# A change to a kernel

A Trainium2 kernel in raw Bass. Each change is traced through the code before it is run; then its result is given, and at the end why.

## The inputs

From the reference program:

~~~python
D_MODEL = 1024
BATCH = 1
SEQ = 256
DEPTH = 2
D_FF = 2816
DN_HEADS = 4
DN_HEAD_DIM = 128
DN_KEY_DIM = DN_HEADS * DN_HEAD_DIM
DN_VAL_DIM = DN_HEADS * DN_HEAD_DIM
DN_CONV = 4
DN_CHUNK = 64
CV_CHANNELS = 512
CV_KERNEL = 31
MLA_HEADS = 4
MLA_Q_LORA = 384
MLA_KV_LORA = 256
MLA_NOPE = 128
MLA_ROPE = 64
MLA_V = 128
ATTN_BLOCK = 128
ROPE_THETA = 10000.0
N_BRANCHES = 3
DEEPNORM_ALPHA = (2 * DEPTH) ** 0.25
DEEPNORM_BETA = (8 * DEPTH) ** -0.25
NORM_EPS = 1e-5
IN_SIZES = (DN_KEY_DIM, DN_KEY_DIM, DN_VAL_DIM, DN_VAL_DIM, DN_HEADS, DN_HEADS,
            2 * CV_CHANNELS, MLA_Q_LORA, MLA_KV_LORA, MLA_ROPE, N_BRANCHES * D_MODEL)
D_IN = sum(IN_SIZES)
N_MIXERS = 2
CONV_WIDTH = 3
ATTN_GROUPS = ((128, 1), (512, 4), (2048, 16))
N_GROUPS = len(ATTN_GROUPS)
HEADS_PER_GROUP = 5
HEAD_DIM = 64
ATTN_WIDTH = N_GROUPS * HEADS_PER_GROUP * HEAD_DIM
N_EXPERTS = 8
TOP_K = 2
D_FF_EXPERT = 2816
RMS_EPS = 1e-6
N_EVEN = (DEPTH + 1) // 2
N_ODD = DEPTH // 2
def setup_inputs(seed=0):
    out = dict(first_inputs(seed))
    for name, value in second_inputs(seed + 1).items():
        if name != "x":
            out[name + "_2"] = value
    return out
def setup_inputs(seed=0):
    import zlib
    import numpy as np
    out = dict(_drawn_inputs(seed))
    spreads = {}
    factors = {'b_gate': 8.0,
     'dn_a_log': 2.888,
     'dn_norm_w': 18.223,
     'cv_glu_b': 7.794,
     'cv_dw_b': 6.033,
     'cv_ln_g': 8.0,
     'cv_ln_b': 8.0,
     'cv_b_pw2': 4.579,
     'mla_q_norm_w': 8.0,
     'mla_kv_norm_w': 8.0}
    for name, (base, spread) in spreads.items():
        noise = np.random.default_rng([zlib.crc32(name.encode()), seed]).standard_normal(out[name].shape)
        drawn = base * np.exp(spread * noise) if base else spread * noise
        out[name] = jnp.asarray(drawn.astype(out[name].dtype))
    for name, factor in factors.items():
        out[name] = (out[name] * factor).astype(out[name].dtype)
    return out
~~~

## The kernel

This version passes the check below. Parts that the changes do not touch are left out, as marked.

~~~python
from contextlib import ExitStack
import numpy as np
import concourse.bass as bass
from concourse import mybir
F32 = mybir.dt.float32
F32R = mybir.dt.float32r
I32 = mybir.dt.int32
ALU = mybir.AluOpType
ACT = mybir.ActivationFunctionType
AX = mybir.AxisListType
P = 128
SEQ, D, DEPTH = 256, 1024, 2
TT = SEQ // P
# ... lines 14 to 16 left out
FB = FSTEP // P
# ... lines 18 to 37 left out
ITEMS = 16
# ... lines 39 to 116 left out
def build(nc, a, out):
    with ExitStack() as ctx:
# ... lines 119 to 139 left out
        mod_sum = sb("mod_sum", [P, 3 * D])
        H = sb("H", [P, TT, D])
        ht_at = nc.sbuf_base
        HT = sb("HT", [P, KD, SEQ])
        ffn_tmp = sb("ffn_tmp", [P, 2 * FB * SEQ])
# ... lines 145 to 171 left out
        arena = sb("arena", [P, 21552])
# ... lines 173 to 179 left out
        banks = ctx.enter_context(nc.psum_tensor("banks", [P, 8, 512], F32))
        acc = banks[:, 0:4, :].rearrange("p (t n) c -> p t (n c)", t=TT)
        act_t = v3(ffn_tmp, FB * SEQ, FB, SEQ)
# ... lines 183 to 194 left out
        def expert_tile(name, rest=False):
            dims = expert_shape(name)
            if name == "d5":
                return v3(mod_rest if rest else mod_sum, 1024, *dims)
# ... lines 199 to 231 left out
        z_tok = v3(mod_sum, 2048, TT, HEADS * HD)
# ... lines 233 to 238 left out
        cv_acc = v3(ffn_tmp, 0, CB, SEQ)
        merged = v3(mod_sum, 0, KD, SEQ)
        branch = v3(ffn_tmp, 0, 2, SEQ)
# ... lines 242 to 271 left out
        a_t = v3(mod_sum, 0, 2, AW)
        a_t2 = v3(mod_unit, 0, 2, AW)
        diag = v3(mod_unit, 0, KD, P)
        experts_sum = v3(arena, 2048, TT, D)
# ... lines 276 to 279 left out
        item_hot, item_tmp = v3(mod_sum, 0, ITEMS, NE), v3(mod_sum, 128, ITEMS, NE)
        item_slot, item_gate = v3(mod_sum, 256, TT, ITEMS), v3(mod_sum, 288, TT, ITEMS)
        item_expert, item_pass = mod_sum[:, 320:336], mod_sum[:, 360:376]
        passes, first_item, end_item = mod_sum[:, 336:344], mod_sum[:, 344:352], mod_sum[:, 352:360]
        count_up = mod_sum[:, 384:512]
        token_rank = v3(mod_sum, 512, TT, NE)
        counts, more = mod_sum[:, 528:536], mod_sum[:, 536:544]
        plan = mod_sum[:, 544:544 + ITEMS + 1].bitcast(I32)
        gate_row = row_g
# ... lines 289 to 318 left out
        mod_summed, mod_col_done = sem("mod_summed"), sem("mod_col_done")
        panel_in = [sem("panel0_in"), sem("panel1_in")]
        norm_in, param_in = sem("norm_in"), sem("param_in")
        var_ready, std_ready, norm_done = sem("var_ready"), sem("std_ready"), sem("norm_done")
# ... lines 323 to 353 left out
        diag_ready, grow_done, grow_ready, conv_ready = sem("diag_ready"), sem("grow_done"), sem("grow_ready"), sem("conv_ready")
# ... lines 355 to 362 left out
        slots_taken, scattered, sum_done = sem("slots_taken"), sem("scattered"), sem("sum_done")
# ... lines 364 to 376 left out
        def expert_done(i, name, before=False):
            return i * E_LOADS + load_number(name) + 1 - (E_LOADS if before else 0)
        def expert_half(i, name, h, before=False):
# ... lines 380 to 409 left out
        def _(sp):
            def row(ap):
                return ap.to_broadcast([P, ap.shape[-1]])
            def columns(s):
                return slice(s * FSTEP, (s + 1) * FSTEP) if isinstance(s, int) else bass.ds(s * FSTEP, FSTEP)
# ... lines 415 to 420 left out
            def down_load(down, n, s):
                sp.wait_ge(down_low, n + s + 1)
                blocks = slice(s * FB, (s + 1) * FB) if isinstance(s, int) else bass.ds(s * FB, FB)
                sp.dma_start(down_w[:], down[:, blocks, :]).then_inc(down_in, 16)
            def ffn_loads(gate, up, down, n, mod=None, extra=None):
                def mod_load(s):
                    if mod is not None:
                        source, m = mod
# ... lines 429 to 448 left out
            def of_layer(name, l):
                w = a[name][bass.ds(l, 1)]
# ... lines 451 to 480 left out
            def panel_load(pieces, parity, l=None, use_name=None):
                at = 0
                for name, r0, nr, c0, cols in pieces:
                    k = -(-nr // P)
                    src = a[name][bass.ds(l, 1), r0:r0 + nr, c0:c0 + cols] if l is not None else a[name][0:1, r0:r0 + nr, c0:c0 + cols]
# ... lines 486 to 497 left out
            def split_load(pieces, use, l):
                name, r0, nr, c0, cols = pieces[0]
                src = a[name][bass.ds(l, 1), r0:r0 + nr, c0:c0 + cols].rearrange("o (k p) n -> p (o k) n", p=P)
# ... lines 501 to 524 left out
            def norm_loads(which, l):
                sp.dma_start(row_g[:], row(a[which + "_g"][bass.ds(l, 1), :])).then_inc(norm_in, 16)
                sp.dma_start(row_b[:], row(a[which + "_b"][bass.ds(l, 1), :])).then_inc(norm_in, 16)
            def param_loads(l):
                def to(at, n, name, pat, **kw):
                    sp.dma_start(rows[at:at + n, 0, :], a[name][bass.ds(l, 1)].rearrange(pat, **kw)).then_inc(param_in, 16)
# ... lines 531 to 539 left out
                sp.dma_start(rows[0:TAPS * CB, 1, :],
                             a["cv_dw_w"][bass.ds(l, 1)].rearrange("o j (b p) -> (o j b) p", p=P)).then_inc(param_in, 16)
                sp.dma_start(norm_row[:], row(a["dn_norm_w"][bass.ds(l, 1), :])).then_inc(param_in, 16)
                sp.dma_start(head_rows[:, 0:HEADS], row(a["dn_a_log"][bass.ds(l, 1), :])).then_inc(param_in, 16)
                sp.dma_start(head_rows[:, HEADS:], row(a["dn_dt_bias"][bass.ds(l, 1), :])).then_inc(param_in, 16)
            sp.dma_start(H[:], a["x"][0].rearrange("(t p) d -> p t d", p=P)).then_inc(setup_in, 16)
# ... lines 546 to 553 left out
            for l in range(DEPTH):
                n = l * FFN_LAYER
                mod = a["mod_w_2"][bass.ds(l, 1)]
# ... lines 557 to 559 left out
                ffn_loads(of_layer("ffn1_w_gate", l), of_layer("ffn1_w_up", l), of_layer("ffn1_w_down", l), n,
                          (mod[:, 0].rearrange("o (k p) n -> p (o k) n", p=P), l * 2), first_extra)
# ... lines 562 to 570 left out
                ffn_loads(of_layer("ffn2_w_gate", l), of_layer("ffn2_w_up", l), of_layer("ffn2_w_down", l), n + NS,
                          (mod[:, 1].rearrange("o (k p) n -> p (o k) n", p=P), l * 2 + 1), lambda: norm_loads("ln3", l))
# ... lines 573 to 590 left out
            last_item = sp.value_load(plan[0:1, ITEMS:ITEMS + 1], min_val=3, max_val=ITEMS - 2)
            def expert(i):
                e = sp.value_load(plan[0:1, i:i + 1] if isinstance(i, int) else plan[0:1, bass.ds(i, 1)], min_val=0, max_val=NE - 1)
                return [a[name][0, bass.ds(e, 1)].rearrange("o (k p) n -> p (o k) n", p=P)
# ... lines 595 to 604 left out
            with sp.Fori(0, last_item) as i:
# ... lines 606 to 612 left out
            sources = expert(last_item)
            for name in E_ORDER[:15] + ["d5"]:
                expert_fetch(last_item, name, sources)
            sp.wait_ge(norm_done, (DEPTH * LN_LAYER + 1) * TT)
            sp.dma_start(row_b[:], row(a["final_g_2"].rearrange("(o d) -> o d", o=1))).then_inc(norm_in, 16)
            for t in range(TT):
                sp.wait_ge(out_ready, 1 + DEPTH * LN_LAYER + t + 1)
                sp.dma_start(out[0, t * P:(t + 1) * P, :], H[:, t, :]).then_inc(stored, 16)
# ... lines 621 to 794 left out
        def expert_turn_pe(pe, s, step):
            pe.wait_ge(unit_ready, step + 2)
            for f in range(expert_cols(s) // P):
                last = turn(banks[:, 3, f * P:(f + 1) * P], ffn_tmp[:, E_WIDTH + f * P:E_WIDTH + (f + 1) * P])
# ... lines 799 to 821 left out
        def expert_pe(pe, i, final=False):
# ... lines 823 to 829 left out
            expert_turn_pe(pe, 0, at)
            expert_up_pe(pe, i, 1, at + 2)
            expert_down_pe(pe, i, 0, at)
            for s in range(2, E_STEPS):
                expert_gate_pe(pe, i, s, at + s + 1)
                expert_turn_pe(pe, s - 1, at + s - 1)
                expert_up_pe(pe, i, s, at + s + 1)
                if s == E_STEPS - 2 and not final:
                    gather_pe(pe, i + 1)
                expert_down_pe(pe, i, s - 1, at + s - 1)
            expert_turn_pe(pe, E_STEPS - 1, at + E_STEPS - 1)
            if not final:
                pe.wait_ge(x_low, (i + 1 + FFNS) * 2 + 2)
                expert_gate_pe(pe, i, 0, at + E_STEPS + 1)
            expert_down_pe(pe, i, E_STEPS - 1, at + E_STEPS - 1, 2 if final else 0)
            if not final:
                expert_up_pe(pe, i, 0, at + E_STEPS + 1)
            pe.wait_ge(slots_split, DEPTH + i + 1)
            pe.wait_ge(weigh_taken, LOWS_END + i + 1)
            if not final:
                pe.wait_ge(x_ready, SECOND_END[1] + i + 2)
            for t in range(TT):
                for c in range(2):
                    bank = banks[:, (2, 6)[t] + c, :]
                    mm(bank, weighT[:, t, :], slot_out[:, c * 512:(c + 1) * 512], start=True, stop=False)
                    last = mm(bank.rearrange("p (a b) -> p a b", a=4), weighT[:, t, :], slot_rest(c), start=False, stop=True)
                last.then_inc(scattered, 1)
        def spin(bank, n):
            for _ in range(n):
                mm(banks[:, bank, :], ident[:], level[:, 0:4, :].rearrange("p i c -> p (i c)"), start=True, stop=True)
        def mod_pe(pe, m, columns, blocks=range(24)):
            pe.wait_ge(mod_summed, m + 1)
            for i, b in enumerate(blocks):
                last = mm(columns[:, i:i + 1], mod_sum[:, b * P:(b + 1) * P], ones[:, 0:1], start=True, stop=True)
            return last
        def turn_h(pe, done, fill=0, mod=None):
            for t in range(TT):
# ... lines 867 to 873 stand in the diff
                    if t == 1 and half == 0:
                        pe.wait_ge(norm_half, done // 2 + 1)
                    elif t == 1:
                        pe.wait_ge(norm_done, done + 2)
                    for j in range(4):
                        b = 4 * half + j
# ... lines 880 to 886 stand in the diff
            act.wait_ge(done, n + s + 1)
            for half in halves(tile):
                act_fn(weights[0][:, half, :], tile[:, half, :], ACT.Copy).then_inc(high, 1)
        def halves(tile):
            k = tile.shape[1] // 2
            return slice(0, k), slice(k, 2 * k)
        def gate_act(act, n, s):
            panel_high(act, n, s, gate_in, gate_done, gate_w, gate_parts, gate_high)
        def up_act(act, n, s):
            panel_high(act, n, s, up_in, up_done, up_w, up_parts, up_high)
        def down_act(act, n, s):
            panel_high(act, n, s, down_in, down_done, down_w, down_parts, down_high)
        def turned_tile(t):
            bank = (6, 4)[t]
            return banks[:, bank:bank + 2, :].rearrange("p h (j c) -> p (h j) c", j=4)
        def turned_act(act, before):
            act.wait_ge(turned, before + 2)
            act_fn(x_parts[0][:, :, 0:P], turned_tile(0), ACT.Copy).then_inc(x_high, 1)
            for half, done in ((slice(0, 4), x_half), (slice(4, 8), x_high)):
                act.wait_ge(turned, before + 2 + half.stop // 4)
                act_fn(x_parts[0][:, half, P:], turned_tile(1)[:, half, :], ACT.Copy).then_inc(done, 1)
        def x_high_act(act, x=x_parts, width=SEQ):
            for half in halves(HT):
                act_fn(x[0][:, half, :], HT[:, half, 0:width], ACT.Copy).then_inc(x_high, 1)
        def silu_act(act, n, s, width, bank=4):
            act.wait_ge(gate_done, n + s + 2)
            act.wait_ge(unit_ready, n + s + 1)
            act_fn(ffn_tmp[:, 0:width], banks[:, bank, 0:width], ACT.Silu).then_inc(silu_done, 1)
        def rest_act(act, dst, bank):
            act_fn(v3(ffn_tmp, dst, FB, SEQ), banks[:, bank:bank + FB, SEQ:], ACT.Copy).then_inc(rest_copied, 1)
        def ffn_act(act, n, last_down=last_down_parts):
            def step(s, first=False, final=False):
                if final or first:
                    silu_act(act, n, s, FB * SEQ, FIRST_BANK if first else 4)
                else:
                    act.wait_ge(gate_done, n + s + 2)
                    act.wait_ge(unit_ready, n + s + 1)
# ... lines 924 to 926 left out
                else:
                    gate_act(act, n, s + 1)
                    if not first:
                        act.wait_ge(gate_added, wide_steps(n, s) + 1)
                        act_fn(ffn_tmp[:, 0:FB * SEQ], ffn_tmp[:, 0:FB * SEQ], ACT.Silu).then_inc(silu_done, 1)
# ... lines 932 to 954 left out
        def expert_silu_act(act, i, s, step, width):
            act.wait_ge(expert_used, expert_half(i, f"g{s}", 1))
            act.wait_ge(unit_ready, step + 1)
            act_fn(ffn_tmp[:, 0:width], banks[:, 4, 0:width], ACT.Silu).then_inc(silu_done, 1)
# ... lines 959 to 992 left out
        def mod_act(act, m, columns):
            act.wait_ge(mod_col_done, m + 1)
            act_fn(mod_col[:, bass.ds(m * 24, columns.shape[1])], columns, ACT.Copy)
        def std_act(act, m, eps, tiles=range(TT)):
            for t in tiles:
                act.wait_ge(var_ready, m * TT - TT + t + 1)
# ... lines 999 to 1004 left out
        tt, ts, stt = nc.vector.tensor_tensor, nc.vector.tensor_scalar, nc.vector.scalar_tensor_tensor
# ... lines 1006 to 1009 left out
        def mod_vec(dve, m, j, cols):
            dve.wait_ge(mod_in, (m * MOD_UNITS + j) * 16 + 16)
            ts(mod_sum[:, cols], mod_w[:, 0, :], misc_col[:, 0:1], None, ALU.mult)
            for k in range(1, KD):
                dve.drain()
                stt(mod_sum[:, cols], mod_w[:, k, :], misc_col[:, k:k + 1], mod_sum[:, cols], ALU.mult, ALU.add)
# ... lines 1016 to 1041 left out
        def unit_vec(dve, n, s, width):
            dve.wait_ge(silu_done, n + s + 2)
            dve.wait_ge(up_done, n + s + 2)
            tt(v3(ffn_tmp, FB * SEQ, width), ffn_tmp[:, 0:width], banks[:, 6, 0:width], ALU.mult).then_inc(unit_ready, 1)
        def add_rest(dst, bank):
            half = v3(ffn_tmp, dst, FB, SEQ)
# ... lines 1048 to 1051 left out
        def unit_wide_vec(dve, n, s):
# ... lines 1053 to 1056 left out
            tt(act_t, v3(ffn_tmp, 0, FB, SEQ), act_t, ALU.mult).then_inc(unit_ready, 1)
        def ffn_vec(dve, n, m=None, last_down=last_down_parts):
            def step(s, final=False):
# ... lines 1060 to 1062 left out
                if m is not None and not final:
                    mod_vec(dve, m, s + 1, bass.ds(s * MOD_COLS + MOD_COLS, MOD_COLS))
# ... lines 1065 to 1090 left out
            with dve.Fori(1, NS - 1) as s:
                step(s)
            step(NS - 1, True)
        def expert_low_vec(dve, i, name, skipped=0, which=(0, 1)):
            tile, rest, high = expert_tile(name), expert_tile(name, True), expert_high(name)
            for h in which:
                half = halves(tile)[h]
                dve.wait_ge(expert_hi, (E_AT + expert_done(i, name)) * 2 - 1 + h)
                tt(rest[:, half, :], tile[:, half, :], high[:, half, :].bitcast(F32), ALU.subtract).then_inc(expert_lo, 1 if h else 1 + skipped)
        def expert_unit_vec(dve, i, s, step, width):
            dve.wait_ge(silu_done, step + 2)
            dve.wait_ge(expert_used, expert_half(i, f"u{s}", 1))
            tt(ffn_tmp[:, E_WIDTH:E_WIDTH + width], ffn_tmp[:, 0:width], banks[:, 5, 0:width], ALU.mult).then_inc(unit_ready, 1)
        def expert_rest_vec(dve, s, step):
            blocks = expert_cols(s) // P
            dve.wait_ge(unit_high, step + 1)
            tt(slot_unit_parts[1][:, 0:blocks, :], banks[:, 3, 0:blocks * P].rearrange("p (f c) -> p f c", f=blocks),
               slot_unit_parts[0][:, 0:blocks, :].bitcast(F32), ALU.subtract).then_inc(act_ready, 1)
        def expert_vec(dve, i, last=False):
            at = E_AT + i * E_STEPS
            expert_low_vec(dve, i, "u1")
            for s in range(1, E_STEPS - 1):
                expert_rest_vec(dve, s - 1, at + s - 1)
                if s == 1:
                    expert_low_vec(dve, i, "d0")
                expert_low_vec(dve, i, f"g{s + 1}")
                expert_unit_vec(dve, i, s, at + s, expert_cols(s))
                expert_low_vec(dve, i, f"u{s + 1}")
                expert_low_vec(dve, i, f"d{s}")
            final = E_STEPS - 1
            expert_rest_vec(dve, final - 1, at + final - 1)
            if not last:
                expert_low_vec(dve, i, "g0", which=(0,))
            expert_unit_vec(dve, i, final, at + final, expert_cols(final))
            if not last:
                x_low_vec(dve, i + FFNS + 1, slot_x_parts, P)
                expert_low_vec(dve, i, "g0", which=(1,))
# ... lines 1128 to 1133 stand in the diff
                slots_vec(dve, i)
                expert_low_vec(dve, i + 1, "g1")
                expert_unit_vec(dve, i, 0, at + E_STEPS, E_WIDTH)
        def slots_vec(dve, i):
            for c in range(2):
                dve.wait_ge(slots_taken, USED_END + i * 2 + c + 1)
                last = tt(slot_rest(c), banks[:, c, :].rearrange("p (a b) -> p a b", a=4),
                          slot_out[:, c * 512:(c + 1) * 512].bitcast(F32).rearrange("p (a b) -> p a b", a=4), ALU.subtract)
            last.then_inc(slots_split, 1)
        def layer_norm(dve, m, scale, whole):
            for t in range(TT):
                if t == 0:
                    dve.wait_ge(tile_done, m)
                else:
                    dve.wait_ge(*whole)
                stt(H[:, t, :], H[:, t, :], scale, acc[:, t, :], ALU.mult, ALU.add)
                dve.drain()
                for half in range(2):
                    nc.vector.bn_stats(stats[:, t, half, :], H[:, t, half * 512:(half + 1) * 512])
                dve.drain()
                nc.vector.bn_aggr(moments[:, t, :], stats[:, t, :, :])
                dve.drain().then_inc(var_ready, 1)
                dve.wait_ge(norm_in, m * 32)
                stt(H[:, t, :], H[:, t, :], moments[:, t, 0:1], row_g[:], ALU.subtract, ALU.mult)
                dve.wait_ge(std_ready, m * TT - TT + t + 1)
                nc.vector.reciprocal(spread[:, t, 1:2], spread[:, t, 0:1])
                dve.drain()
                if t == 0:
                    stt(H[:, t, :], H[:, t, :], spread[:, t, 1:2], row_b[:], ALU.mult, ALU.add).then_inc(norm_done, 1)
                else:
                    stt(H[:, t, 0:512], H[:, t, 0:512], spread[:, t, 1:2], row_b[:, 0:512], ALU.mult, ALU.add).then_inc(norm_half, 1)
                    stt(H[:, t, 512:D], H[:, t, 512:D], spread[:, t, 1:2], row_b[:, 512:D], ALU.mult, ALU.add).then_inc(norm_done, 1)
        def mixer_pe(pe, l):
            def panel_ready(use):
                pe.wait_ge(panel_in[use % 2], l * LANDED_LAYER[use % 2] + landed(use))
                return panel[use % 2]
            def pair_bank(i):
# ... lines 1171 to 1187 left out
            def turn_tile(t, bank):
                pe.wait_ge(norm_done, l * 6 + 2 + t + 1)
                for half in range(2):
                    for j in range(4):
                        b = 4 * half + j
                        last = turn(banks[:, bank + half, j * P:(j + 1) * P], H[:, t, b * P:(b + 1) * P])
# ... lines 1194 to 1202 left out
            mod_pe(pe, l * 2, banks[:, 5, 256:264], range(16, 24))
# ... lines 1204 to 1239 left out
            mod_pe(pe, l * 2, banks[:, 5, 0:16], range(16)).then_inc(mod_col_done, 1)
# ... lines 1241 to 1485 left out
        def param_act(act, l):
            act.wait_ge(param_turned, l + 1)
            act_fn(pcol[:, 0:ROWS], banks[:, 5, 0:ROWS], ACT.Copy)
            act_fn(mod_col[:, bass.ds(l * 48 + 16, 8)], banks[:, 5, 256:264], ACT.Copy)
# ... lines 1490 to 1699 left out
        def mixer_vec(dve, l):
# ... lines 1701 to 1722 left out
            for part_ in (PI_A, PI_B, PI_C):
                dve.drain()
                stt(angle, turns, -part_, angle, ALU.mult, ALU.add)
# ... lines 1726 to 1728 left out
            ts(turns, other, float(np.pi), -TWO_PI, ALU.is_gt, ALU.mult)
            dve.drain()
            tt(other, other, turns, ALU.add)
            dve.drain()
            ts(arena[:, 0:2 * P], arena[:, 0:2 * P], PI_SAFE, -PI_SAFE, ALU.min, ALU.max)
            dve.drain().then_inc(rope_ready, 2)
            nc.vector.memset(raw[:, :, 0:4], 0.0)
            low(1, 6)
            dve.drain()
            dve.wait_ge(param_ready, l + 1)
            dve.wait_ge(pair_taken, l * 23 + 6)
            for j in range(4):
                for b in range(12):
                    w = pcol[:, ROW_CONV + 12 * j + b:ROW_CONV + 12 * j + b + 1]
                    if j == 0:
                        ts(conv[:, b, :], raw[:, b, 1:1 + SEQ], w, None, ALU.mult)
                    else:
                        stt(conv[:, b, :], raw[:, b, 1 + j:1 + j + SEQ], w, conv[:, b, :], ALU.mult, ALU.add)
                if j < 3:
                    low(6 + j, 7 + j)
                    dve.drain()
            dve.drain().then_inc(qkv_conv, 1)
            low(9, 10)
            dve.wait_ge(pair_taken, l * 23 + 10)
            tt(glu_pad[:, :, 32:32 + SEQ], glu_a, glu_s, ALU.mult)
            def taps(first, last):
                for j in range(first, last):
                    dve.drain()
                    for b in range(CB):
                        w = dwcol[:, CB * j + b:CB * j + b + 1]
                        src = glu_pad[:, b, 2 + j:2 + j + SEQ]
                        if j == 0:
                            ts(cv_acc[:, b, :], src, w, pcol[:, ROW_DWB + b:ROW_DWB + b + 1], ALU.mult, ALU.add)
                        else:
                            stt(cv_acc[:, b, :], src, w, cv_acc[:, b, :], ALU.mult, ALU.add)
            low(10, 11)
            taps(0, 3)
# ... lines 1766 to 1772 stand in the diff
            dve.drain()
            ts(soft_n, soft_x, -1.0, None, ALU.mult)
            dve.drain()
# ... lines 1776 to 1781 stand in the diff
            dve.drain()
            tt(soft_x, soft_x, soft_n, ALU.add)
            dve.drain()
            for t in range(TT):
                tt(log_g[:, 4 * t:4 * t + 4], soft_x[:, 4 * t:4 * t + 4], neg_a, ALU.mult)
            dve.wait_ge(tok_std, l + 1)
            nc.vector.reciprocal(tok_scale, tok_sum)
            dve.drain()
            for i in range(4):
                dst = (q_tok if i < 2 else k_tok)[:, i % 2, :, :]
                last = tt(dst, banks[:, i, :].rearrange("p (h c) -> p h c", h=HEADS), wide(tok_scale[:, 4 * i:4 * i + 4], HEADS, HD), ALU.mult)
            last.then_inc(tok_scaled, 1)
            low(14, 16)
            dve.wait_ge(v_done, l + 1)
            nc.vector.tensor_copy(g_wide.rearrange("p t h c -> p (t h) c"), wide(log_g, TT * HEADS, P)).then_inc(decay_in, 1)
# ... lines 1797 to 1803 stand in the diff
            nc.vector.tensor_copy(small[:, 16:48], banks[:, 0, 0:32]).then_inc(cum_taken, 1)
            dve.drain()
            for t in range(TT):
                for h in range(HEADS):
                    row = banks[:, 2 + t, h * P:(h + 1) * P]
                    col = cum[:, 4 * t + h:4 * t + h + 1]
                    ts(lower[:, t, h, :], row, col, 0.0, ALU.subtract, ALU.max)
                    ts(qk[:, t, h, :], row, col, 0.0, ALU.subtract, ALU.min)
            tt(dec_scale, total, cum, ALU.subtract)
            dve.drain().then_inc(clamp_ready, 1)
            low(18, 19)
            dve.wait_ge(decay_ready, l + 1)
            tt(lower.rearrange("p t h c -> p (t h) c"), lower.rearrange("p t h c -> p (t h) c"),
               one(strict[:]).to_broadcast([P, TT * HEADS, P]), ALU.mult)
            tt(qk.rearrange("p t h c -> p (t h) c"), qk.rearrange("p t h c -> p (t h) c"),
               one(prefix[:]).to_broadcast([P, TT * HEADS, P]), ALU.mult)
            dve.wait_ge(e_row_ready, l + 1)
            tt(k_scale, beta, cum_e, ALU.mult)
            dve.drain()
            k8 = k_tok.rearrange("p t h c -> p (t h) c")
            tt(k_beta.rearrange("p t h c -> p (t h) c"), k8, wide(k_scale, TT * HEADS, HD), ALU.mult)
            tt(k_dec.rearrange("p t h c -> p (t h) c"), k8, wide(dec_scale, TT * HEADS, HD), ALU.mult)
            dve.wait_ge(back_copied, l * 2 + 1)
            for t in range(TT):
                stt(e_row[:, t, :, :], e_row[:, t, :, :], DN_SCALE, qT[:, :, t * P:(t + 1) * P], ALU.mult, ALU.mult)
            low(19, 21)
            dve.wait_ge(kk_done, l + 1)
            for t in range(TT):
                for h in range(HEADS):
                    stt(lower[:, t, h, :], banks[:, t, h * P:(h + 1) * P], beta[:, 4 * t + h:4 * t + h + 1], lower[:, t, h, :], ALU.mult, ALU.mult)
            for t in range(TT):
                f = qk[:, t, :, :].rearrange("p h c -> p (h c)")
                stt(f, banks[:, 2 + t, :], DN_SCALE, f, ALU.mult, ALU.mult)
            dve.drain()
            def part_vec(i):
                tt(part.rearrange("p t h c -> p (t h) c"), lower.rearrange("p t h c -> p (t h) c"),
                   level[:, i + 1:i + 2, :].to_broadcast([P, TT * HEADS, P]), ALU.mult).then_inc(part_ready, 1)
            inv8 = inv.rearrange("p t h c -> p (t h) c")
# ... lines 1842 to 1859 left out
            taps(17, 22)
            for i in range(5):
# ... lines 1862 to 1873 left out
                if i < 4:
                    taps((22, 25, 29, 30)[i], (25, 29, 30, TAPS)[i])
# ... lines 1876 to 1904 left out
            def cv_merge(j):
                dve.wait_ge(y_done, l * 12 + j + 1)
                for half in range(2):
                    b = 2 * j + half
                    last = stt(merged[:, b, :], banks[:, 4 + j, half * SEQ:(half + 1) * SEQ], pcol[:, ROW_PW + b:ROW_PW + b + 1],
                               HT[:, b, :], ALU.add, ALU.mult)
                last.then_inc(y_merged, 1)
            for c in range(4):
# ... lines 1913 to 1919 left out
                if c < 3:
# ... lines 1921 to 1923 left out
                    else:
                        for h in range(HEADS):
                            last = stt(states[c % 2][:, h, :], states[(c + 1) % 2][:, h, :], chunk_e[:, 4 * c + h:4 * c + h + 1], banks[:, 2, h * HD:(h + 1) * HD],
# ... lines 1927 to 2028 left out
        def _(pe):
# ... lines 2030 to 2037 left out
            for l in range(DEPTH):
                n = l * FFN_LAYER
                turn_h(pe, l * 6, mod=l * 2 - 1 if l else None)
# ... lines 2041 to 2044 left out
                spin(0, 1)
                ffn_pe(pe, n + NS, l * 2 + 1, LAST_DOWN[l])
            pe.wait_ge(norm_done, DEPTH * 6 + 1)
            mod_pe(pe, 2 * DEPTH - 1, banks[:, 0, 0:24]).then_inc(mod_col_done, 1)
            def norm_pe(j):
                for t in range(TT):
                    if t == 1:
                        spin(1, NORM_SPINS[j])
# ... lines 2053 to 2092 left out
            pe.wait_ge(grow_ready, 1)
# ... lines 2094 to 2108 left out
                for k in range(KD):
                    last = mm(banks[:, 4 + t, 0:PANEL], HT[:, k, t * P:(t + 1) * P], tile[:, k, :], start=k == 0, stop=k == KD - 1)
                last.then_inc(pair_done, 1)
            pe.wait_ge(mix_low, DEPTH + 2)
            for use in SECOND_ROWS:
                i = 2 * (use - 8)
                cols = SECOND_PANELS[use][1][0][4]
                if i >= 4:
                    pe.wait_ge(pair_taken, TAKEN + 8 + i - 2)
                for h in range(2):
                    weights = second_half_ready(2 * SECOND_SPLITS.index(use) + h)
                    for t in range(TT):
                        for j in range(4):
                            k = 4 * h + j
                            last = split_mm(banks[:, 4 + (i + t) % 4, 0:cols], [v[:, k, t * P:(t + 1) * P] for v in second_x_parts],
                                            [w[:, j, :] for w in weights], k == 0, k == KD - 1)
                        if h == 1:
                            last.then_inc(pair_done, 1)
                    if h == 0:
                        last.then_inc(half_used, 1)
            pe.wait_ge(pair_taken, TAKEN + 8 + 12)
            for t in range(TT):
                pe.wait_ge(a_rotated, t + 1)
                for q in range(8):
                    for half in range(2):
                        b = 2 * (q // 2) + half
                        n = min(P, AW - b * P)
                        c = (q % 2) * AW + b * P
                        last = turn(banks[0:n, q, half * SEQ + t * P:half * SEQ + (t + 1) * P], a_rot[:, t, c:c + n])
                    if t == TT - 1:
                        last.then_inc(a_turned, 1)
            for h in range(AH):
                if h >= 8:
                    pe.wait_ge(a_masked, h - 7)
                else:
                    pe.wait_ge(a_qk_ready, h // 2 + 1)
                    pe.wait_ge(a_k_ready, TT + h // 2 + 1)
                r, b = slice((h % 2) * AD, (h % 2 + 1) * AD), h // 2
# ... lines 2147 to 2153 stand in the diff
                    pe.wait_ge(a_exp, h + 1)
                    if h >= 4:
                        pe.wait_ge(a_pT_ready, h - 3)
                    for i in range(3):
                        last = turn(banks[:, 4 + h % 4, i * P:(i + 1) * P], a_s[:, h, i * P:(i + 1) * P])
                    last.then_inc(a_pT_done, 1)
                if h:
                    g = h - 1
                    pe.wait_ge(a_pT_ready, g + 1)
                    c = (g % 8) * AD
                    v = a_v[:, :, g * AD:(g + 1) * AD]
                    mm(banks[:, g // 8, c:c + AD], a_pT[:, g, 0, :], v[:, 0, :], start=True, stop=True)
                    mm(banks[:, 2 + g // 8, c:c + AD], a_pT[:, g, 1, :], v[:, 0, :], start=True, stop=False)
                    last = mm(banks[:, 2 + g // 8, c:c + AD], a_pT[:, g, 2, :], v[:, 1, :], start=False, stop=True)
            last.then_inc(a_o_done, 1)
            for t in range(TT):
                pe.wait_ge(a_o_ready, t + 1)
                for q in range(4):
                    for half in range(2):
                        b = 2 * q + half
                        n = min(P, AW - b * P)
                        last = turn(banks[0:n, 4 + q, half * SEQ + t * P:half * SEQ + (t + 1) * P], a_o[:, t, b * P:b * P + n])
                    if t == TT - 1:
                        last.then_inc(a_oT_done, 1)
            pe.wait_ge(a_oT_ready, 4)
            tiles = [v3(panel_ready(14 + i), 0, 4, D) for i in range(2)]
            for t in range(TT):
                for k in range(KD):
                    n = min(P, AW - k * P)
                    for c in range(2):
                        last = mm(banks[:, 2 * t + c, :], a_oT[0:n, k, t * P:(t + 1) * P], tiles[k // 4][0:n, k % 4, c * 512:(c + 1) * 512],
                                  start=k == 0, stop=k == KD - 1)
                last.then_inc((tile_done, mix_done)[t], 1)
            norm_pe(3)
            for t in range(TT):
                for k in range(KD):
                    last = mm(banks[:, 6, t * NE:(t + 1) * NE], HT[:, k, t * P:(t + 1) * P], router[:, k, :], start=k == 0, stop=k == KD - 1)
            last.then_inc(route_done, 1)
            spin(5, 3)
# ... lines 2193 to 2200 left out
            spin(5, 10)
            pe.wait_ge(plan_ready, 1)
            last_item = pe.value_load(plan[0:1, ITEMS:ITEMS + 1], min_val=3, max_val=ITEMS - 2)
# ... lines 2204 to 2207 left out
            with pe.Fori(0, last_item) as i:
                expert_pe(pe, i)
            expert_pe(pe, last_item, True)
        @block.scalar
        def _(act):
# ... lines 2213 to 2239 left out
            def rms_act(j, tiles=range(TT)):
                for t in tiles:
                    if j == 0:
                        act.wait_ge(norm_done, 2 * NORMS + t + 1)
                    else:
                        act.wait_ge(var_ready, (NORMS + j) * TT + t + 1)
                    act_fn(rms_square[j], H[:, t, :], ACT.Square, accum_out=moments[:, t, 1:2])
                    act.drain()
                    act_fn(spread[:, t, 0:1], moments[:, t, 1:2], ACT.Sqrt, scale=1.0 / D, bias=RMS_EPS).then_inc(std_ready, 1)
            def grow_act(j):
                act.wait_ge(grow_done, j + 1)
                for i in range(2):
                    last = act_fn(gate_row[:, i * 512:(i + 1) * 512], banks[:, 2 + i, :], ACT.Copy)
                last.then_inc(grow_ready, 1)
# ... lines 2254 to 2372 left out
            last_item = act.value_load(plan[0:1, ITEMS:ITEMS + 1], min_val=3, max_val=ITEMS - 2)
# ... lines 2374 to 2382 left out
            with act.Fori(0, last_item) as i:
                expert_act(act, i, weigh_act, gathered_act, slots_act)
            expert_act(act, last_item, weigh_act, gathered_act, slots_act, True)
            rms_act(4)
        @block.vector
        def _(dve):
# ... lines 2389 to 2397 left out
            def norm_start(j):
                tt(mod_col[:, 24 * j:24 * j + 24], mod_col[:, 24 * j:24 * j + 24], mod_bias[:, 24 * j:24 * j + 24], ALU.add)
                dve.drain()
                stt(mod_scale, mod_col[:, 24 * j + 8:24 * j + 16], 1.0, mod_bias[:, 96 + 8 * j:104 + 8 * j], ALU.add, ALU.mult)
# ... lines 2402 to 2404 left out
            for l in range(DEPTH):
# ... lines 2406 to 2409 left out
                if l:
                    dve.wait_ge(mod_col_done, l * 2)
# ... lines 2412 to 2423 left out
            def norm_tile(j, t):
# ... lines 2425 to 2427 left out
                ts(normed[j][:, t, :], H[:, t, :], spread[:, t, 1:2], None, ALU.mult).then_inc(norm_done, 1)
# ... lines 2429 to 2436 left out
            def residual_start(j):
                dve.wait_ge(grow_ready, j + 1)
                if j + 1 < 4:
                    norm_start(j + 1)
            def residual_tile(j, src, t):
                tt(ffn_tmp[:], src[:, t, :], gate_row[:], ALU.mult)
                dve.drain()
                tt(H[:, t, :], H[:, t, :], ffn_tmp[:], ALU.add)
                dve.drain().then_inc(var_ready, 1)
            dve.drain().then_inc(var_ready, TT)
# ... lines 2447 to 2472 left out
            for i in range(4):
# ... lines 2474 to 2476 left out
                for j in range(3):
                    dve.drain()
                    for b in (2 * i, 2 * i + 1):
# ... lines 2480 to 2482 left out
                        else:
                            stt(conv_o[:, b, :], v_pad[:, b, 2 + j:2 + j + SEQ], w, conv_o[:, b, :], ALU.mult, ALU.add)
# ... lines 2485 to 2491 left out
            residual_start(0)
            gate_vec(dve, FFN2, 0)
            dve.wait_ge(tile_done, NORMS + 1)
            residual_tile(0, acc, 0)
            norm_tile(1, 0)
            dve.wait_ge(mix_done, DEPTH + 1)
            residual_tile(0, acc, 1)
# ... lines 2499 to 2505 left out
            residual_start(1)
            dve.wait_ge(tile_done, NORMS + 2)
            residual_tile(1, acc, 0)
            norm_tile(2, 0)
            dve.wait_ge(down_done, FFN2 + NS + 1)
            residual_tile(1, acc, 1)
# ... lines 2512 to 2587 left out
            residual_start(2)
            dve.wait_ge(tile_done, NORMS + 3)
            residual_tile(2, acc, 0)
            norm_tile(3, 0)
            dve.wait_ge(mix_done, DEPTH + 2)
            residual_tile(2, acc, 1)
# ... lines 2594 to 2597 left out
            nc.vector.memset(experts_sum, 0.0)
# ... lines 2599 to 2614 left out
            stt(r_rest, r_hot1, -3e38, r_log, ALU.mult, ALU.add)
# ... lines 2616 to 2630 left out
            stt(passes, counts, float(P), passes, ALU.is_gt, ALU.add)
# ... lines 2632 to 2639 left out
            def by_item(ap):
                return ap.rearrange("p (i o) -> p i o", o=1).to_broadcast([P, ITEMS, NE])
            def by_expert(ap):
                return ap.rearrange("p (o e) -> p o e", o=1).to_broadcast([P, ITEMS, NE])
# ... lines 2644 to 2648 left out
            tt(item_tmp, by_item(count_up[:, 0:ITEMS]), by_expert(end_item), ALU.is_gt)
# ... lines 2650 to 2652 left out
            ts(plan[:, 0:ITEMS], item_expert, float(NE - 1), None, ALU.min)
            ts(plan[:, ITEMS:], end_item[:, NE - 1:], -1.0, None, ALU.add)
# ... lines 2655 to 2660 left out
            tt(item_pass, count_up[:, 0:ITEMS], item_pass, ALU.subtract)
# ... lines 2662 to 2666 left out
            def weigh_vec(i):
                for t in range(TT):
                    last = ts(weigh[:, t, :], count_up, mod_sum[:, bass.ds(256 + t * ITEMS + i, 1)], None, ALU.is_equal)
                last.then_inc(weigh_ready, 1)
            def pick_vec(i):
                for t in range(TT):
                    last = ts(pick[:, t, :], count_up, mod_sum[:, bass.ds(256 + t * ITEMS + i, 1)], None, ALU.is_equal)
                last.then_inc(pick_ready, 1)
            dve.drain().then_inc(sum_done, 2)
            last_item = dve.value_load(plan[0:1, ITEMS:ITEMS + 1], min_val=3, max_val=ITEMS - 2)
            pick_vec(0)
            expert_low_vec(dve, -1, "g0")
            x_low_half(dve, FFNS, 0, slot_x_parts, P)
            dve.wait_ge(route_exp, 2)
            ts(r_w1, r_exp, 1.0, None, ALU.add)
            dve.drain()
            nc.vector.reciprocal(r_w1, r_w1)
            dve.drain()
            tt(r_exp, r_exp, r_w1, ALU.mult)
            tt(r_hot1, r_hot1, wide(r_w1, TT, NE), ALU.mult)
            dve.drain()
            tt(r_hot2, r_hot2, wide(r_exp, TT, NE), ALU.mult)
            dve.drain()
            tt(v3(small, 256, TT, NE), r_hot1, r_hot2, ALU.add)
            dve.drain()
            x_low_half(dve, FFNS, 1, slot_x_parts, P)
            expert_low_vec(dve, -1, "u0", 2)
            expert_low_vec(dve, 0, "g1", which=(0,))
            for t in range(TT):
                pick_expert(item_gate[:, t, :], route[:, t * NE:(t + 1) * NE])
                if t == 0:
                    expert_low_vec(dve, 0, "g1", which=(1,))
                    expert_unit_vec(dve, -1, 0, E_AT, E_WIDTH)
            weigh_vec(0)
            pick_vec(1)
            def sum_vec(i):
                for t in range(TT):
                    dve.wait_ge(scattered, i * 2 + t + 1)
                    b = (2, 6)[t]
                    stt(experts_sum[:, t, :], banks[:, b:b + 2, :].rearrange("p b c -> p (b c)"), mod_sum[:, bass.ds(288 + t * ITEMS + i, 1)],
                        experts_sum[:, t, :], ALU.mult, ALU.add).then_inc(sum_done, 1)
            with dve.Fori(0, last_item) as i:
                expert_vec(dve, i)
                sum_vec(i)
                weigh_vec(i + 1)
# ... lines 2712 to 2722 stand in the diff
                nc.vector.reciprocal(spread[:, t, 1:2], spread[:, t, 0:1])
                dve.drain()
                stt(H[:, t, :], H[:, t, :], spread[:, t, 1:2], row_b[:], ALU.mult, ALU.mult).then_inc(out_ready, 1)
_INS = ['x', 'positions', 'ln1_g', 'ln1_b', 'ffn1_w_gate', 'ffn1_w_up', 'ffn1_w_down', 'w_in', 'b_gate', 'dn_conv_w',
        'dn_a_log', 'dn_dt_bias', 'dn_norm_w', 'dn_w_o', 'cv_glu_b', 'cv_dw_w', 'cv_dw_b', 'cv_ln_g', 'cv_ln_b',
        'cv_w_pw2', 'cv_b_pw2', 'mla_q_norm_w', 'mla_w_uq', 'mla_kv_norm_w', 'mla_w_ukv', 'mla_w_o', 'w_out', 'ln2_g',
        'ln2_b', 'ffn2_w_gate', 'ffn2_w_up', 'ffn2_w_down', 'ln3_g', 'ln3_b', 'c_2', 'positions_2', 'mod_w_2',
        'mod_b_2', 'norm_g_2', 'conv_w_in_2', 'conv_w_2', 'conv_w_out_2', 'ffn_w_gate_2', 'ffn_w_up_2', 'ffn_w_down_2',
        'attn_w_qkv_2', 'attn_w_o_2', 'router_w_2', 'moe_w_gate_2', 'moe_w_up_2', 'moe_w_down_2', 'final_g_2']
def kernel(**inputs):
    import numpy as _np
    import concourse.bacc as _bacc
    from concourse import mybir as _mybir
    from concourse.bass_utils import run_bass_kernel_spmd as _run
    nc = _bacc.Bacc("TRN2", target_bir_lowering=False, num_devices=1)
    arrays, args = {}, {}
    for name in _INS:
        v = _np.ascontiguousarray(inputs[name])
        arrays[f"in_{name}_dram"] = v
        args[name] = nc.dram_tensor(f"in_{name}_dram", v.shape, _mybir.dt.from_np(v.dtype), kind="ExternalInput").ap()
    out = nc.dram_tensor("out_0_dram", (1, SEQ, D), F32, kind="ExternalOutput").ap()
    build(nc, args, out)
    r = _run(nc, [arrays], core_ids=[0])
    return r.results[0]["out_0_dram"]
~~~

## The check

Each version is built for the chip and then run in the instruction-level simulator with its race detector on. The run must end, and the outputs must be finite and agree with the reference within bounds. A version can fail by a data race, a semaphore race, a deadlock, NaN or inf, wrong values, a read of memory that it has not written, or a refusal by the build. The simulator fills memory that was never written with NaN and refuses most reads of bytes that still belong to an earlier tile.

## Change 1, to the kernel above

~~~diff
--- before.py
+++ after.py
@@ -867,7 +867,7 @@
                 if t == 1 and fill:
                     spin(5, fill)
                 if t == 1 and mod is not None:
-                    mod_pe(pe, mod, banks[:, 0, 0:12], range(12))
+                    mod_pe(pe, mod, banks[:, 0, 0:18], range(18))
                 if t == 0:
                     pe.wait_ge(norm_done, done + 1)
                 for half in range(2):
@@ -880,7 +880,7 @@
                         last = turn(banks[:, (6, 4)[t] + half, j * P:(j + 1) * P], H[:, t, b * P:(b + 1) * P])
                     last.then_inc(turned, 1)
             if mod is not None:
-                mod_pe(pe, mod, banks[:, 0, 12:24], range(12, 24)).then_inc(mod_col_done, 1)
+                mod_pe(pe, mod, banks[:, 0, 18:24], range(18, 24)).then_inc(mod_col_done, 1)
         act_fn = nc.scalar.activation
         def panel_high(act, n, s, landed_, done, tile, weights, high):
             act.wait_ge(landed_, (n + s) * 16 + 16)
@@ -1128,6 +1128,9 @@
             expert_low_vec(dve, i, f"d{final}", 2 if last else 0)
             expert_rest_vec(dve, final, at + final)
             if last:
+                dve.wait_ge(grow_ready, 4)
+                for t in range(TT):
+                    tt(experts_sum[:, t, :], experts_sum[:, t, :], gate_row[:], ALU.mult)
                 slots_vec(dve, i)
             else:
                 expert_low_vec(dve, i, "u0")
@@ -1766,7 +1769,6 @@
             low(11, 12)
             taps(3, 11)
             low(12, 14)
-            taps(11, 13)
             dve.wait_ge(lora_taken, l + 1)
             for t in range(TT):
                 tt(soft_x[:, 4 * t:4 * t + 4], logits[:, t, 0:HEADS], head_rows[:, HEADS:], ALU.add)
@@ -1776,6 +1778,7 @@
             tt(soft_n, soft_n, soft_x, ALU.min).then_inc(soft_ready, 1)
             dve.wait_ge(tok_sq, l + 1)
             nc.vector.tensor_reduce(tok_sum, qk_sq.rearrange("p a h c -> p (a h) c"), AX.X, ALU.add).then_inc(tok_var, 1)
+            taps(11, 12)
             dve.wait_ge(gate_log, l + 1)
             ts(soft_x, soft_x, 0.0, None, ALU.max)
             ts(neg_a, neg_a, -1.0, None, ALU.mult)
@@ -1797,7 +1800,7 @@
             dve.wait_ge(v_copied, l + 1)
             tt(v_beta.rearrange("p t h c -> p (t h) c"), v_beta.rearrange("p t h c -> p (t h) c"), wide(beta, TT * HEADS, HD), ALU.mult)
             low(16, 17)
-            taps(13, 15)
+            taps(12, 15)
             low(17, 18)
             taps(15, 17)
             dve.wait_ge(cum_done, l + 1)
@@ -2147,7 +2150,7 @@
                 mm(banks[:, h % 8, 0:P], a_qT[r, b, 0:P], a_kT[r, b, 0:P], start=True, stop=True)
                 mm(banks[:, h % 8, P:3 * P], a_qT[r, b, P:], a_kT[r, b, :], start=True, stop=True).then_inc(a_scored, 1)
             pe.wait_ge(a_masked, 8)
-            spin(7, 7)
+            spin(7, 4)
             pe.wait_ge(a_masked, AH)
             for h in range(AH + 1):
                 if h < AH:
@@ -2712,11 +2715,17 @@
                 pick_vec(i + 2)
                 dve.drain()
             expert_vec(dve, last_item, True)
-            sum_vec(last_item)
-            dve.drain()
-            residual_start(3)
-            for t in range(TT):
-                residual_tile(3, experts_sum, t)
+            for t in range(TT):
+                tt(H[:, t, :], H[:, t, :], experts_sum[:, t, :], ALU.add)
+            dve.drain()
+            for t in range(TT):
+                b = (2, 6)[t]
+                dve.wait_ge(scattered, last_item * 2 + t + 1)
+                stt(ffn_tmp[:], banks[:, b:b + 2, :].rearrange("p b c -> p (b c)"), mod_sum[:, bass.ds(288 + t * ITEMS + last_item, 1)],
+                    gate_row[:], ALU.mult, ALU.mult)
+                dve.drain()
+                tt(H[:, t, :], H[:, t, :], ffn_tmp[:], ALU.add)
+                dve.drain().then_inc(var_ready, 1)
             dve.wait_ge(norm_in, NORMS * 32 + 16)
             for t in range(TT):
                 dve.wait_ge(std_ready, (NORMS + 4) * TT + t + 1)
~~~

### Trace

1. Hunks, in order.
 - `turn_h`: column matmuls split 18+6 instead of 12+12, in bank 0.
 - `expert_vec(last)`: waits `grow_ready` 4, then scales `experts_sum` in place by `gate_row`, before `slots_vec`.
 - Mixer taps: `taps(11, 13)` and `taps(13, 15)` become `taps(11, 12)` (placed after `tok_var`) and `taps(12, 15)`.
 - Attention: `spin(7, 7)` becomes `spin(7, 4)`.
 - Tail: `sum_vec(last_item)`, a drain, `residual_start(3)` and `residual_tile(3, ...)` go. In their place come H += `experts_sum`, a drain, then per tile a wait on `scattered`, an stt from PSUM into `ffn_tmp`, and H += `ffn_tmp`.

2. `turn_h`. Columns 0..17 read `mod_sum` up to 18*128 = 2304 of 3072, and columns 18..23 read up to 3072, so all 24 are covered. Does the larger first part hit bank 0 while VectorE reads it? `acc` gives t=0 banks 0 and 1, and t=1 banks 2 and 3. The first part is issued at t=1, after t=0's `pe.wait_ge(norm_done, done + 1)`, and `layer_norm` has read `acc[:, 0, :]` well before that increment. Both parts wait on `mod_summed` at m+1, which already covers every column. `mod_col_done` sits on the last matmul, and matmuls complete in order. The columns are single-shot groups with start and stop both set, so clearing bits in the bank harms no data.

3. Taps. The sequence is now 0-3, 3-11, 11-12, 12-15, 15-17, 17-22, then 22-25, 25-29, 29-30, 30-TAPS. Each tap appears once, in the same order. `taps` drains before each j, so the `cv_acc` chain holds. With `taps(11, 13)` gone, is a drain lost ahead of `soft_x`? Its inputs are `logits`, guarded by `lora_taken`, and `head_rows`, which a DMA loads; neither is a preceding vector result on the printed lines. The moved tap adds a drain between the `soft_n` min and `ts(soft_x, ...)`, which only strengthens that place. `tok_var` is raised before the moved tap. `v_beta` is not touched by `taps`.

4. Spin. Three fewer scratch matmuls go into bank 7, with no semaphore on them. The next line, `pe.wait_ge(a_masked, AH)`, still guards the reuse of the bank.

5. Algebra of the tail. Before: H + gate*(S_prev + w*last). Now: H + gate*S_prev, then + (last*w)*gate. These are equal up to rounding. The stt takes one PSUM tensor, one `[P, 1]` scalar and one SBUF row, and writes SBUF, which is legal. Its shapes are 1024 columns each, and `ffn_tmp` was already used as such a row by `residual_tile`.

6. Semaphores of the tail. `grow_ready` 4 was awaited in `residual_start(3)` and is now awaited earlier. Can it deadlock? The printed `expert_pe` body and the end of the PE block hold no gate-row work after the expert loop. The PE matmuls and the ACT calls of `grow_act` that produce the fourth row are left out and not guessed at. `residual_start(3)` did nothing else, since j+1 < 4 is false. `var_ready` still rises once per tile. The last item's two `sum_done` increments vanish. The printed PE code has no work after the final expert; its `sum_done` wait is not printed, but it would have to precede the final scatter, whose own `scattered` was what the removed increments followed, so it cannot need them.

7. `ffn_tmp` reuse. ACT's silu and the PE turns read or write it in the final step. The `scattered` waits follow every final PE turn in program order, and the silu precedes the unit product. At t=1 the rewrite follows the drain after the t=0 H addition. This closes.

8. PSUM reads of banks (2, 3) and (6, 7) wait for `scattered` at last_item*2+1 and +2, the values `sum_vec` used. Tile 1's PSUM and `item_gate` reads now fall after `var_ready` for tile 0. Whether `rms_square[4]` shares their bytes is in left-out lines.

9. `experts_sum` into the scaling. The last loop trip ends `sum_vec(i)`, `weigh_vec(i + 1)`, `pick_vec(i + 2)`, `dve.drain()`. The scaling tts read after that drain, so their input is ordered.

10. `experts_sum` out of the scaling. The vector queue is now:
 - `tt(experts_sum[:, 0, :], ..., gate_row[:], ALU.mult)`, then the same for tile 1, with no drain and no increment;
 - `slots_vec`: wait `slots_taken` (c=0), tt, wait `slots_taken` (c=1), tt with `slots_split` +1;
 - `tt(H[:, 0, :], H[:, 0, :], experts_sum[:, 0, :], ALU.add)`, then tile 1;
 - only then `dve.drain()`.

 Does some wait order the write before the read? `slots_taken` rises from ACT's evacuation of the last down product. That depends on PE, which depends on `act_ready` from `expert_rest_vec(dve, final, ...)`, issued before the scaling, so the chain does not contain the scaling's completion. `slots_split` rises after it, but nothing VectorE awaits before the H addition comes back from it. The first such wait is `scattered`, after the addition.

11. Do three intervening tts suffice? The Trainium skill's page on VectorE perf modes says its per-op pipeline flush does not make a same-engine read-after-write safe, and that a semaphore or one intervening op removed the stale read in measurement. The chip might therefore read good data. The check is a race detector needing an ordering, and the kernel's habits show what it accepts. The mixer's conv loop has 12 independent instructions plus `low(...)` per j and still drains. `taps` drains with four blocks per j. `tt(r_exp, ...)`, then `tt(r_hot1, ...)`, is drained before `r_hot2` reads `r_exp`. No printed passing line reads a vector result across mere intervening instructions.

12. The H addition itself: its earlier H writers are long drained, and the following drain orders H for the final additions. No other gap appears.

13. Ranking: the one fault is the unordered write and read of `experts_sum` on VectorE, in both tiles, on every schedule, because no drain or returning semaphore stands between. Values would probably be right in practice, so the detector would be what reports it. The remaining doubt is whether it counts the intervening instructions as order. The forecast is a data race on `experts_sum`.

Verdict before the run: it fails with a data race (chance of passing: 22 in 100).

### Result

The version failed with a data race.

~~~text
RaceCondition: Single-core race (core 0)
READ(arena) without proper synchronization with prior op WRITE(arena) which is DVE instruction #2688, but this READ is only synchronized with DVE instructions through #2687.
Prior Instruction I-16074 : DVE TensorTensor wait:S[grow_ready]>=4 out=[dt.float32@arena_set+2048:[[21552, 128], [1, 1024]]] in=[dt.float32@arena_set+2048:[[21552, 128], [1, 1024]], dt.float32@row_g_set:[[1024, 128], [1, 1024]]] op=AluOpType.mult 
Current Instruction I-16086 : DVE TensorTensor out=[dt.float32@H_set:[[2048, 128], [1, 1024]]] in=[dt.float32@H_set:[[2048, 128], [1, 1024]], dt.float32@arena_set+2048:[[21552, 128], [1, 1024]]] op=AluOpType.add 
~~~

## Trying a fix

Step 10 found this fault. I-16074 is the tile 0 `tt` that scales `experts_sum`, at `arena` offset 2048, and is instruction #2688. I-16086 is the H addition that reads it, ordered only through #2687. A drain must stand between them; directly before the additions it covers both tiles.

~~~diff
--- before.py
+++ after.py
@@ -2716,4 +2716,5 @@
                 dve.drain()
             expert_vec(dve, last_item, True)
+            dve.drain()
             for t in range(TT):
                 tt(H[:, t, :], H[:, t, :], experts_sum[:, t, :], ALU.add)
~~~

The drain completes both scaling products before either H addition reads `experts_sum`, and it changes no semaphore count. It waits only for vector work already issued, whose waits do not depend on later vector instructions, so it brings no deadlock. What remains is a fault that the first one hid: the reuse of `ffn_tmp`, the left-out readers of `sum_done`, or `rms_square[4]` sharing bytes with the tile 1 scalar in `mod_sum`. Chance of passing: 80 in 100.

The patched version passed the check.

The run confirms the cure; the patched version was not run on a chip. "A drain must stand between them" is too strong: a VectorE wait on an increment raised by the scaling would also order the read. No run tested the other hunks alone, so none of them is proven.

## Why change 1 failed

The rule comes from the message: a VectorE read needs an explicit ordering with the earlier VectorE write of the same bytes; instructions in between do not count.

In the passing kernel the last writer of `experts_sum` was `sum_vec(last_item)`, and the `dve.drain()` after it ordered `residual_tile(3, ...)`.

On a chip the checker alone likely objects: three VectorE instructions lie between write and read for each tile. The measurement that step 11 cites covers other operand patterns.

The trace in hindsight. Step 10 decided it. One detail in step 11 is false: "12 independent instructions plus `low(...)` per j"; the code has `if j < 3`, so `low` runs in three of the four trips. Its conclusion stands. The result settles step 13's doubt: the detector does not count intervening instructions as order. Step 2 ("already covers every column") rested on a `mod_summed` increment that is left out, and step 6 on left-out `sum_done` waits and on the left-out PE matmuls and `grow_act` calls behind `grow_ready`. The patched version passed with those hunks in place, so the simulator accepts them together, along with the moved taps and step 8's open question about `rms_square`; that says nothing about a chip.

To carry over. When a VectorE instruction reads bytes that an earlier instruction of the same queue wrote, as after this moved in-place scaling, look for a `drain`, or a wait that depends on the write's own completion, between write and read; unrelated instructions and waits that reach back only to earlier work give the checker no order.
